# A change to a kernel

A Trainium2 kernel in raw Bass. Each change is traced through the code before it is run; then its result is given, and at the end why.

## The inputs

From the reference program:

~~~python
D_MODEL = 1024
BATCH = 1
SEQ = 128
DEPTH = 1
DEC_BATCH = 1
DEC_SEQ = 512
PAST_LEN = 128
GRID_W = 64
MLSTM_WIDTH = 1024
MLSTM_HEADS = 4
MLSTM_HEAD_DIM = MLSTM_WIDTH // MLSTM_HEADS
MLSTM_CHUNK = 64
S5_WIDTH = 512
S5_GROUP = 16
S5_GROUPS = S5_WIDTH // S5_GROUP
S5_STATE = 64
N_EXPERTS = 16
EXPERT_FF = 1536
CAPACITY_FACTOR = 2
N_DIRS = 2
N_MOD = 6
EPS = 1e-6
IN_SPLITS = [MLSTM_WIDTH, 2 * MLSTM_WIDTH, 3 * MLSTM_WIDTH, 4 * MLSTM_WIDTH,
             4 * MLSTM_WIDTH + 4 * MLSTM_HEADS,
             4 * MLSTM_WIDTH + 4 * MLSTM_HEADS + S5_WIDTH,
             4 * MLSTM_WIDTH + 4 * MLSTM_HEADS + S5_WIDTH + D_MODEL]
IN_COLS = 4 * MLSTM_WIDTH + 4 * MLSTM_HEADS + S5_WIDTH + 2 * D_MODEL
kernel_name = "hybrid_mlstm_s5_ec_diffusion_step"
~~~

The reference program's inputs, by name, type and shape:

~~~text
x_prompt: float32 [1, 128, 1024]
x_sample: float32 [1, 512, 1024]
state_mlstm_C: float32 [1, 1, 2, 4, 256, 256]
state_mlstm_n: float32 [1, 1, 2, 4, 256]
state_mlstm_m: float32 [1, 1, 2, 4]
state_s5_re: float32 [1, 1, 2, 32, 64]
state_s5_im: float32 [1, 1, 2, 32, 64]
c: float32 [1, 1024]
c_ctx: float32 [1024]
w_ada: float32 [1, 1024, 6144]
b_ada: float32 [1, 6144]
norm_mix: float32 [1, 1024]
norm_ffn: float32 [1, 1024]
w_in: float32 [1, 1024, 6672]
b_gate: float32 [1, 4, 4]
head_norm: float32 [1, 4, 256]
s5_a_re: float32 [1, 2, 32, 64]
s5_a_im: float32 [1, 2, 32, 64]
s5_log_dt: float32 [1, 2, 32]
s5_b_re: float32 [1, 32, 64, 16]
s5_b_im: float32 [1, 32, 64, 16]
s5_c_re: float32 [1, 2, 32, 16, 64]
s5_c_im: float32 [1, 2, 32, 16, 64]
s5_d: float32 [1, 512]
w_glu: float32 [1, 512, 512]
b_glu: float32 [1, 512]
w_pA: float32 [1, 1024, 1024]
w_pB: float32 [1, 512, 1024]
w_out: float32 [1, 1024, 1024]
w_router: float32 [1, 1024, 16]
b_router: float32 [1, 16]
w_e1: float32 [1, 16, 1024, 1536]
w_e3: float32 [1, 16, 1024, 1536]
w_e2: float32 [1, 16, 1536, 1024]
norm_final: float32 [1024]
~~~

## The kernel

This version passes the check below. Parts that the changes do not touch are left out, as marked.

~~~python
from contextlib import ExitStack
import numpy as np
import concourse.bass as bass
from concourse import mybir
F32 = mybir.dt.float32
F32R = mybir.dt.float32r
U32 = mybir.dt.uint32
I32 = mybir.dt.int32
ALU = mybir.AluOpType
ACT = mybir.ActivationFunctionType
AX = mybir.AxisListType
P = 128
D = 1024
KD = D // P
LAT, CTX = 512, 128
TOK = LAT + CTX
TH = TOK // 2
NT = TOK // P
H, DH = 4, 256
MW = H * DH
# ... lines 21 to 30 left out
NRAW = 3
NG, TJ, NJ = 4, 32, 3
# ... lines 33 to 40 left out
NSLOT = 3
# ... lines 42 to 49 left out
        self.eng, self.sem, self.n = eng, sem, 0
# ... lines 51 to 54 left out
def program(nc, ar, out):
    with ExitStack() as ctx:
        def sb(name, shape, dt=F32, stack=None):
            return (stack or ctx).enter_context(nc.sbuf_tensor(name, shape, dt))
        sems = {}
        def sem(name):
            if name not in sems:
                sems[name] = ctx.enter_context(nc.semaphore(name))
            return sems[name]
# ... lines 64 to 69 left out
        PS = [ctx.enter_context(nc.psum_tensor(f"bank{i}", [P, 512], F32)) for i in range(8)]
        par = sb("par", [P, PC_N])
        consts = sb("consts", [P, 3, P])
        ident, mask_f, mask_b = consts[:, 0, :], consts[:, 1, :], consts[:, 2, :]
# ... lines 74 to 77 left out
        xT = sb("xT", [P, KD, TOK])
        h_high = nc.alloc_sbuf_tensor_at("h_high", [P, KD, TOK], F32R, offset=xT_at)
# ... lines 80 to 85 stand in the diff
        gtab = spent[:, NT * E:NT * E + 2 * NRAW * KD].rearrange("p (w j k) -> p w j k", w=2, j=NRAW)
        hT_at = nc.sbuf_base
# ... lines 88 to 94 left out
        spare = place[:, 2 * NSLOT:3 * NRAW].rearrange("p x n -> p (x n)")
# ... lines 96 to 114 left out
        UNITS = 18
        def chunk_end(c):
            return UNITS * (c // 4) + ((4, 8, 13, 18)[c % 4] if c < 4 * H else (4, 6)[c - 4 * H])
# ... lines 118 to 121 left out
        def chunk_of(memory, c):
            if c < 4 * H:
                x, n, at = memory[:, 2 * (c % 4 // 2):2 * (c % 4 // 2) + 2], 512, 256 * (c % 2)
            else:
                x, n, at = memory[:, 0:2], 384, 256 * (c % 2)
            return x.rearrange("p x n -> p (x n)")[:, 0:KD * n].rearrange("p (k n) -> p k n", k=KD)[:, :, at:min(at + 256, n)]
# ... lines 128 to 151 left out
        landed, before, per_slot, last_in = [], [], [0] * (NSLOT + 1), [None] * (NSLOT + 1)
# ... lines 153 to 194 left out
        def act_ada(act, c, bank):
            act.wait_ge(sem("ada_done"), c + 1)
            act.activation(adar[:, c % 2, :], PS[bank][:, :], ACT.Copy).then_inc(sem("ada_row"), 1)
# ... lines 198 to 256 left out
        def act_modulate(act, n, dst, ks=range(KD)):
            for k in ks:
# ... lines 259 to 261 left out
                act.activation(dst[:, k, 0:LAT], sq[:, k % 2, 0:LAT], ACT.Identity,
                               scale=gain[:, n, k, 0:1], bias=modT[:, 24 * n + k, 0:1])
                act.activation(dst[:, k, LAT:TOK], sq[:, k % 2, LAT:TOK], ACT.Identity,
                               scale=gain[:, n, k, 1:2],
                               bias=modT[:, 24 * n + k, 1:2]).then_inc(sem("modulated"), 1)
# ... lines 267 to 287 left out
        with ExitStack() as st:
# ... lines 289 to 319 left out
            def _(act):
# ... lines 321 to 326 left out
                a(act.activation(t5[:, 0, :], s5p[:, 2, :], ACT.Exp))
                act.wait_ge(sem("s5_step"), 1)
                a(act.activation(t5[:, 3, :], t5[:, 1, :], ACT.Exp))
                act.activation(rho[:], t5[:, 1, :], ACT.Exp, scale=float(L)).then_inc(sem("s5_curve"), 1)
                act.wait_ge(sem("s5_step"), 2)
                a(act.activation(t5[:, 4, :], t5[:, 2, :], ACT.Sin))
                act.activation(t5[:, 5, :], t5[:, 2, :], ACT.Sin, scale=0.5).then_inc(sem("s5_curve"), 1)
# ... lines 334 to 355 left out
            def _(dve):
# ... lines 357 to 407 left out
                dve.tensor_reduce(sel4[:], ident.rearrange("p (g x) -> p x g", g=4)[:, 0:16, :], AX.X,
# ... lines 409 to 441 left out
        CB = W[:, 0, 0:2048].rearrange("p (r g x) -> p r g x", r=2, g=QG)
# ... lines 443 to 448 stand in the diff
            sp.wait_ge(sem(f"u_out{m % 2}"), 16 * (m // 2 + 1))
# ... lines 450 to 486 left out
        with ExitStack() as st:
# ... lines 488 to 533 left out
            def _(act):
                a = chain(act, "act")
                act.wait_ge(sem("gate_abs"), 1)
                a(act.activation(gt, gt, ACT.Exp, scale=-1.0))
                act.activation(gt, gt, ACT.Ln, bias=1.0).then_inc(sem("gate_ln"), 1)
                def out_u(m):
# ... lines 540 to 543 left out
                    act.activation(dst[:, 0:JL, :], PS[2 + m % 2][:, :].rearrange("p (j i) -> p j i", i=L), ACT.Copy)
                    act.activation(dst[:, JL:J, :], PS[4 + m % 2][:, 0:CTX].rearrange("p (j i) -> p j i", i=L),
                                   ACT.Copy).then_inc(sem("u_copied"), 1)
# ... lines 547 to 594 left out
        with ExitStack() as st:
# ... lines 596 to 598 left out
            CAo = spare[:, 4096:6144].rearrange("p (r g x) -> p r g x", r=2, g=QG)
# ... lines 600 to 602 left out
            T = sb("T", [P, QG, P], F32, st)
# ... lines 604 to 731 left out
            def _(act):
# ... lines 733 to 736 left out
                def turned_coefficients(q, r):
                    for b in range(2):
                        act.wait_ge(sem("cb_turned"), 4 * q + 2 * r + b + 1)
                        act.activation(CT[:, r, 4 * b:4 * b + 4, :].rearrange("p g j -> p (g j)"),
                                       PS[2 + b][:], ACT.Copy).then_inc(sem("ct_copied"), 1)
                def additions(q, r):
                    if q and r == 0:
                        act.wait_ge(sem("xp_copied"), q)
                    for b in range(2):
# ... lines 746 to 748 left out
                        act.activation(V[F, r, gg, 1:JL + 1], src[F, :, 0:JL], ACT.Copy)
                        act.activation(V[F, r, gg, JL + 2:NS_], src[F, :, JL:J], ACT.Copy)
                        act.activation(V[B, r, gg, 1:JL + 1], src[B, :, 0:JL][:, :, ::-1], ACT.Copy)
                        act.activation(V[B, r, gg, JL + 2:NS_], src[B, :, JL:J][:, :, ::-1],
                                       ACT.Copy).then_inc(sem("v_copied"), 1)
# ... lines 754 to 756 left out
                for d in range(2):
                    act.activation(R[:, 2 + d, 0:LAT], negM[:, d, 0:LAT], ACT.Exp, bias=gpar[:, 4 + d:5 + d])
                    ins = act.activation(R[:, 4 + d, :], cum[:, d, :], ACT.Exp, scale=-1.0)
# ... lines 760 to 762 left out
                for q in range(NQ):
# ... lines 764 to 766 left out
                    for x in range(4):
                        act.activation(Kt[:, x:QG:4, :],
                                       PS[6][32 * x:32 * x + GC, 0:2 * (2 * L - 1) * GC].rearrange("p (s n) -> p s n", s=2),
                                       ACT.Copy).then_inc(sem("lags_copied"), 1)
# ... lines 771 to 775 left out
                    for r in range(2):
                        dst = CAo[:, r].rearrange("p g (i c) -> p g i c", c=GC)
                        act.activation(dst[F], CA[F, r, :, 1:L + 1, :], ACT.Copy)
                        ins = act.activation(dst[B], CA[B, r, :, 0:L, :], ACT.Copy)
# ... lines 780 to 789 left out
                    for b in range(2):
                        act.wait_ge(sem("s5_y_done"), 2 * q + b + 1)
                        c0 = (QG * q + 4 * b) * GC
                        act.activation(zC[:, :, c0:c0 + 4 * GC].rearrange("p i (g c) -> p g i c", c=GC),
                                       PS[b][0:J, :].rearrange("p (g i c) -> p g i c", g=4, i=L),
                                       ACT.Copy).then_inc(sem("z_copied"), 1)
# ... lines 796 to 799 left out
            def _(dve):
# ... lines 801 to 803 left out
                for q in range(NQ):
# ... lines 805 to 833 left out
                    v(dve.tensor_tensor(kd[:], bc(s5d[:, g].unsqueeze(2), [GC, QG, GC]),
                                        bc(ident[0:GC, 0:GC].unsqueeze(1), [GC, QG, GC]), ALU.mult))
# ... lines 836 to 882 left out
        haT = spare[:, 0:KD * TOK].rearrange("p (k t) -> p k t", k=KD)
        with ExitStack() as st:
            qk = sb("qk", [P, 2, 4, TOK], F32, st)
            vt = sb("vt", [P, 2, NT, DH + 1], F32, st)
            og = sb("og", [P, 2, NT, DH], F32, st)
            PW = LAT * 5 // 2 + CTX
            Pm = sb("Pm", [P, 2, PW], F32, st)
            negMd = sq
            Qs = rsb[:, 0:2 * (DH + 1)].rearrange("p (b n) -> p b n", b=2)
            nd = sb("nd", [P, 2, DH + 1], F32, st)
            rr = sb("rr", [P, 2], F32, st)
            hacc = sb("hacc", [P, NT, DH], F32, st)
            junk = sb("junk", [P, DH], F32, st)
# ... lines 896 to 904 stand in the diff
            wgl = qk[:, 1].rearrange("p m t -> p (m t)")[:, 0:4 * SW].rearrange("p (k n) -> p k n", k=4)
# ... lines 906 to 912 stand in the diff
                sp.dma_start(wgl.rearrange("p k n -> p (k n)"), ar["w_glu"]).then_inc(sem("wglu_in"), 16)
                sp.dma_start(wr[:].rearrange("p k e -> p (k e)"), ar["w_router"]).then_inc(sem("wr_in"), 16)
                load_weights(sp, CH_H + 2)
                for h in range(H):
# ... lines 917 to 919 left out
                    for d in range(2):
                        sp.dma_start(C0[:, 2 * d:2 * d + 2, :], Cn[h, d]).then_inc(sem("c0_in"), 16)
                    load_weights(sp, CH_H + 2 * h + 4)
                load_weights(sp, CH_M + NSLOT)
# ... lines 924 to 938 stand in the diff
            @block.tensor
            def _(pe):
                def bank_free(u):
                    if u >= 3:
                        pe.wait_ge(sem("proj_copied"), u - 2)
                def turn_z(b):
                    if b >= 4:
                        pe.wait_ge(sem("z_in"), b - 3)
                    for i in range(4):
                        mm = pe.transpose(PS[4 + b % 4][:, i * J:(i + 1) * J],
                                          zC[:, 4 * (b % 2) + i, (b // 2) * P:(b // 2 + 1) * P], ident[0:J, 0:J])
# ... lines 950 to 976 left out
                def project_tokens(c, u):
                    pe.wait_ge(sem("split_low"), KD + c + 1)
                    high, low = chunk_high(c), chunk_low(c)
                    for t in range(NT):
                        bank_free(u)
                        tt = slice(t * P, (t + 1) * P)
                        for k in range(KD):
                            pe.matmul(PS[u % 3][:, 0:DH], h_high[:, k, tt], high[:, k, :], start=(k == 0), stop=False)
                            pe.matmul(PS[u % 3][:, 0:DH], h_high[:, k, tt], low[:, k, :], start=False, stop=False)
                            mm = pe.matmul(PS[u % 3][:, 0:DH], h_low[:, k, tt], high[:, k, :], start=False,
# ... lines 987 to 989 left out
                def proj_qk(h):
                    project_features(4 * h, UNITS * h)
                    project_features(4 * h + 1, UNITS * h + 4)
                def proj_vo(h):
                    project_tokens(4 * h + 2, UNITS * h + 8)
                    project_tokens(4 * h + 3, UNITS * h + 13)
# ... lines 996 to 1002 stand in the diff
                        pe.wait_ge(sem("glu_sig"), 4)
# ... lines 1004 to 1008 left out
                    pe.wait_ge(sem("proj_copied"), UNITS * h + 8)
                    for s in range(NT):
# ... lines 1011 to 1014 left out
                        for k in range(2):
                            if s < 4:
                                mm = pe.matmul(PS[6 + s % 2][:, :], qk[:, b, 2 + k, s * P:(s + 1) * P],
                                               qk[:, b, k, 0:LAT], start=(k == 0), stop=(k == 1))
                            else:
                                mm = pe.matmul(PS[5][:, 2 * P:3 * P], qk[:, b, 2 + k, LAT:TOK],
                                               qk[:, b, k, LAT:TOK], start=(k == 0), stop=(k == 1))
                        mm.then_inc(sem("scores_done"), 1)
                def values(h):
                    b = h % 2
                    pe.wait_ge(sem("p_ready"), NT * (h + 1))
                    pe.wait_ge(sem("proj_copied"), UNITS * h + 13)
                    if h == 0:
                        pe.wait_ge(sem("sel_ready"), 2)
                    pe.wait_ge(sem("c0_in"), 32 * (h + 1))
                    for n in range(10):
# ... lines 1031 to 1033 left out
                        if t < 4:
                            for k in range(2):
                                pe.matmul(PS[6 + d][:, 0:DH + 1], qk[:, b, k, t * P:(t + 1) * P],
# ... lines 1037 to 1040 left out
                        for s in ss:
# ... lines 1042 to 1044 left out
                                o = OFF[d][s] + (t - s if d == 0 else t) * P
                            mm = pe.matmul(PS[3 + d][:, 0:DH + 1], Pm[:, d, o:o + P], vt[:, b, s, :],
# ... lines 1047 to 1057 stand in the diff
                        for f in range(2):
                            for t in range(n):
# ... lines 1060 to 1072 stand in the diff
                    glu(m)
                pe.wait_ge(sem("split_low"), KD)
                proj_qk(0)
                proj_vo(0)
                for h in range(H):
# ... lines 1078 to 1080 left out
                    else:
                        project_features(4 * H, UNITS * H)
# ... lines 1083 to 1085 left out
                    else:
                        project_features(4 * H + 1, UNITS * H + 4)
                    turn(h)
            @block.scalar
            def _(act):
                a = chain(act, "act")
                def glu_sigmoid(m):
# ... lines 1093 to 1096 left out
                    act.activation(sg[:, m % 2, 0:LAT], PS[4 + m % 2][:, :], ACT.Sigmoid, bias=b)
                    act.activation(sg[:, m % 2, LAT:TOK], PS[6 + m % 2][:, 0:CTX], ACT.Sigmoid,
                                   bias=b).then_inc(sem("glu_sig"), 1)
                def round_weights(c):
                    if c < NCH:
                        have_weights(act, chunk_piece(c))
                        if c >= 2:
# ... lines 1104 to 1109 stand in the diff
                        act.wait_ge(sem("units_done"), u + 1)
                        act.activation(qk[:, h % 2, m, t], PS[u % 3][:, 0:TH], ACT.Copy,
                                       scale=DH ** -0.5 if m < 2 else 1.0).then_inc(sem("proj_copied"), 1)
                        if j % 4 == 0:
                            round_weights(4 * h + j // 4 + 1)
                def out_vo(h):
                    for j in range(2 * NT):
                        u = UNITS * h + 8 + j
                        act.wait_ge(sem("units_done"), u + 1)
                        if j < NT:
                            act.activation(vt[:, h % 2, j, 0:DH], PS[u % 3][:, 0:DH],
                                           ACT.Copy).then_inc(sem("proj_copied"), 1)
                        else:
                            act.activation(og[:, h % 2, j - NT, :], PS[u % 3][:, 0:DH],
                                           ACT.Sigmoid).then_inc(sem("proj_copied"), 1)
# ... lines 1125 to 1130 stand in the diff
                        act.activation(qk[:, 0, j // 2, j % 2 * TH:(j % 2 + 1) * TH], PS[u % 3][:, 0:TH],
                                       ACT.Sigmoid).then_inc(sem("proj_copied"), 1)
                        if j == 0:
                            round_weights(NCH - 1)
                def decays(h):
                    act.wait_ge(sem("negmd_ready"), h + 1)
                    for s in range(NT):
                        for d in range(2):
                            col = colT[:, s, d, h:h + 1]
# ... lines 1140 to 1146 stand in the diff
                            ins = act.activation(Pm[:, d, dg:dg + P], negMd[:, d, s * P:(s + 1) * P], ACT.Exp, bias=col)
                            if d == 0 and s < 3:
                                ins = act.activation(Pm[:, d, o + P:o + (4 - s) * P], PS[3][:, (s + 1) * P:LAT],
                                                     ACT.Exp, bias=col)
                            if d == 1 and s > 0:
                                ins = act.activation(Pm[:, d, o:o + s * P], PS[4][:, 0:s * P], ACT.Exp, bias=col)
                        ins.then_inc(sem("decay_ready"), 1)
                def inter(h):
                    for n in range(8):
# ... lines 1156 to 1159 left out
                        act.activation(Qs[:, d, :], PS[6 + d][:, 0:DH + 1], ACT.Copy,
                                       scale=colT[:, t, 2 + d, h:h + 1]).then_inc(sem("inter_ready"), 1)
# ... lines 1162 to 1164 left out
                def finish(h):
                    for r, bank in enumerate((5, 3, 4)):
                        act.wait_ge(sem("h_turned"), 3 * h + r + 1)
                        w = 256 if r < 2 else P
                        for f in range(2):
# ... lines 1170 to 1180 stand in the diff
                    act.activation(h_high[:, k, :], hT[:, k, :], ACT.Copy).then_inc(sem("split_high"), 1)
                round_weights(0)
# ... lines 1183 to 1203 left out
            def _(dve):
# ... lines 1205 to 1209 left out
                def weigh(h):
                    dve.wait_ge(sem("m_spread"), h + 1)
                    for d, mask in enumerate((mask_f, mask_b)):
                        dve.tensor_tensor(negMd[:, d, 0:LAT].rearrange("p (s t) -> p s t", s=4),
                                          PS[3 + d][:, :].rearrange("p (s t) -> p s t", s=4),
                                          bc(mask.unsqueeze(1), [P, 4, P]), ALU.add)
                        ins = dve.tensor_tensor(negMd[:, d, LAT:TOK], PS[5][:, d * P:(d + 1) * P], mask, ALU.add)
# ... lines 1217 to 1229 left out
                def combine(h):
                    for n in range(10):
                        t, d = n // 2, n % 2
                        dve.wait_ge(sem("pv_done"), 10 * h + n + 1)
                        if t < 4:
                            dve.wait_ge(sem("inter_ready"), 8 * h + n + 1)
                            dve.tensor_tensor(nd[:, d, :], PS[3 + d][:, 0:DH + 1], Qs[:, d, :],
                                              ALU.add).then_inc(sem("nd_ready"), 1)
                        else:
                            dve.tensor_copy(nd[:, d, :], PS[3 + d][:, 0:DH + 1]).then_inc(sem("nd_ready"), 1)
# ... lines 1240 to 1242 left out
                        v(dve.scalar_tensor_tensor(rr[:], nd[:, :, DH], -1.0, nd[:, :, DH], ALU.mult, ALU.max))
# ... lines 1244 to 1246 left out
                        v(dve.tensor_scalar(x, nd[:, 0, 0:DH], rr[:, 0:1], None, ALU.mult))
                        v(dve.scalar_tensor_tensor(x, nd[:, 1, 0:DH], rr[:, 1:2], x, ALU.mult, ALU.add))
                        dve.wait_ge(sem("proj_copied"), UNITS * h + 13 + t + 1)
                        v(dve.tensor_tensor(x, x, og[:, h % 2, t, :], ALU.mult))
                        v(dve.scalar_tensor_tensor(junk[:], x, 1.0, x, ALU.mult, ALU.mult, accum_out=ssq[:, t:t + 1]))
                def finish(h):
                    v(dve.tensor_scalar(ssq[:], ssq[:], 1.0 / DH, EPS, ALU.mult, ALU.add))
# ... lines 1254 to 1256 left out
                        ins = dve.tensor_scalar(hacc[:, t, :], hacc[:, t, :], rs5[:, t:t + 1], None, ALU.mult)
                    ins.then_inc(sem("hn_ready"), 1)
# ... lines 1259 to 1268 stand in the diff
                    dve.tensor_copy(dst, PS[4 + b % 4][:, 0:4 * J].rearrange("p (i j) -> p i j", i=4)
                                    ).then_inc(sem("z_in"), 1)
# ... lines 1271 to 1280 left out
                dve.memset(vt[:, :, :, DH:DH + 1], 1.0).then_inc(sem("sel_ready"), 1)
# ... lines 1282 to 1296 left out
                dve.tensor_copy(negM_parts[64:64 + H], rest).then_inc(sem("sel_ready"), 1)
# ... lines 1298 to 1313 left out
        ring_tail = []
        def ring(n):
# ... lines 1316 to 1318 left out
            return ring_tail[0][:, s - len(SLOTS), :]
# ... lines 1320 to 1323 left out
        def load_piece(sp, n):
            name, e, c = moe_pieces[n]
            sp.dma_start(ring(n), ar["w_e" + name[1]][e, c]).then_inc(sem(f"part_in{n % NR}"), 16)
        with ExitStack() as st:
# ... lines 1328 to 1353 left out
            def _(sp):
# ... lines 1355 to 1369 left out
                for n in range(3):
                    load_piece(sp, n)
                sp.wait_ge(sem("parts_ready"), ends["O0"])
                load_piece(sp, 3)
                sp.wait_ge(sem("parts_ready"), ends["O1"])
                load_piece(sp, 4)
            @block.tensor
            def _(pe):
# ... lines 1378 to 1429 left out
                for n, (rows, width, at) in enumerate(((hT[:, 5, :], E, 0), (hT[:, 6, :], 1, NT * E))):
                    pe.wait_ge(sem("presum" if n == 0 else "squares"), 4 if n == 0 else 2 * KD + 1)
                    for t in range(NT):
                        pe.matmul(PS[5][:, at + width * t:at + width * t + width], rows[:, t * P:(t + 1) * P],
                                  pick[:, 0:width], start=True, stop=True)
            @block.scalar
            def _(act):
                for n, (kind, m, k) in enumerate(steps):
# ... lines 1438 to 1443 left out
                    act.activation(a_h[:, n % RING, :], a_raw, ACT.Copy)
                    act.activation(w_h[:, n % RING, 0:width], w_raw, ACT.Copy).then_inc(sem("high_ready"), 1)
# ... lines 1446 to 1456 left out
                act.activation(hT[:, 6, 0:LAT], PS[2][:, :], ACT.Copy)
                act.activation(hT[:, 6, LAT:TOK], PS[3][:, 0:CTX], ACT.Copy).then_inc(sem("squares"), 1)
            @block.gpsimd
            def _(pool):
# ... lines 1461 to 1463 left out
                for w, table in ((0, gain[:, 1]), (1, modT[:, 24:32, :])):
                    for g in range(NG):
                        for b in range(4):
                            to, at = slice(TJ * g, TJ * g + TJ), slice(TJ * b, TJ * b + TJ)
                            for s, j in ((0, slice(0, 2)), (1, slice(2, 3))):
                                v(pool.tensor_copy(gtab[to, w, j, b:KD:4],
                                                   bc(table[at, 2 * g:2 * g + 2, s].unsqueeze(1), [TJ, j.stop - j.start, 2])))
# ... lines 1471 to 1479 left out
            def _(dve):
# ... lines 1481 to 1510 left out
                for n in range(len(steps)):
# ... lines 1512 to 1516 left out
                    if n == 2:
                        dve.wait_ge(sem("shift_done"), 1)
                        for s in range(2):
                            ins = dve.tensor_scalar(cdiag[:, s, :], ident[0:E, 0:E], PS[7][0:E, s:s + 1], float(D),
# ... lines 1521 to 1548 left out
        gvr = sb("gvr", [P, NJ, E], F32, moe)
        gidx = sb("gidx", [CAP, E], I32, moe)
        gidxc = sb("gidxc", [CAPC, 1], I32, moe)
        gidx4 = sb("gidx4", [P, NJ, E], I32, moe)
        ring_tail.append(sb("ring_tail", [P, NR - len(SLOTS), PIECE], F32, moe))
# ... lines 1554 to 1567 left out
        topv = sb("topv", [E, NJ, NG, TJ], F32, moe)
        topf = sb("topf", [E, NJ, NG, TJ], F32, moe)
        gcol = sb("gcol", [P, 1], F32, moe)
        rows = hT[:].rearrange("p k t -> p (k t)")
        xe = sb("xe", [P, 2, NJ, D // NG], F32, moe)
        ys = rows[0:CAP, 2 * D:4 * D].rearrange("p (b d) -> p b d", b=2)
        x = rows[:, 0:2 * NJ * KD * TJ].rearrange("p (b j k c) -> p b j k c", b=2, j=NJ, k=KD)
        h2q = ar["h2"].rearrange("t (q d) -> (t q) d", q=NG)
        sl = sq[:].rearrange("p a b -> p (a b)")[:, 0:NJ * FC].rearrange("p (j f) -> p j f", j=NJ)
        hid = xflat[:, 1536:1536 + NJ * FC].rearrange("p (j f) -> p j f", j=NJ)
        hidT = xflat[:, 2688:2688 + 2 * NJ * FC].rearrange("p (b j f) -> p b j f", b=2, j=NJ)
# ... lines 1579 to 1584 left out
        def x2_row(t):
            return xrow[:, t, :] if t < 2 else ring_tail[0][:, 4, (t - 2) * D:(t - 1) * D]
        def scaled_row(t):
# ... lines 1588 to 1594 stand in the diff
                if t:
                    sp.wait_ge(sem("pool_step"), 3 + t)
# ... lines 1597 to 1612 stand in the diff
            v(pool.memset(topf[:], 0.0))
            for g in range(NG):
# ... lines 1615 to 1617 left out
            for t in range(1, NT):
                pool.wait_ge(sem("row_taken"), RAW_AT[t])
# ... lines 1620 to 1622 left out
        def route_tensor(pe):
            def turn_x2(t):
                if t >= 2:
                    pe.wait_ge(sem("row_taken"), RAW_AT[t - 2])
                for k in range(KD):
# ... lines 1628 to 1633 stand in the diff
            for t in range(NT):
# ... lines 1635 to 1642 stand in the diff
                    for b in range(2):
                        o = 256 * s + P * b
# ... lines 1645 to 1650 stand in the diff
                mm = pe.transpose(PS[5][:, E * j:E * j + E], topf[:, j].rearrange("e g t -> e (g t)"), ident[0:E, 0:E])
            mm.then_inc(sem("route_turned"), 1)
            for j in range(NJ):
                pe.matmul(PS[4][TJ * j:TJ * j + TJ, 0:E], topf[:, j, 0, :], ident[0:E, 0:E], start=True, stop=True)
            pe.wait_ge(sem("route_step"), 6)
            for j in range(NJ):
# ... lines 1657 to 1662 stand in the diff
                if t == 0:
                    for x in range(2):
                        ins = act.activation(scaled_row(t)[:, x * 512:(x + 1) * 512], PS[X2_BANK[t] + x][:, :], ACT.Copy,
                                             scale=rsc[:, t:t + 1])
                    ins.then_inc(sem("row_taken"), 1)
# ... lines 1668 to 1673 stand in the diff
            act.activation(rs[:, 0:1], meanw[:, 0:1], ACT.Exp)
            act.wait_ge(sem("route_step"), 2)
# ... lines 1676 to 1681 stand in the diff
            act.wait_ge(sem("pool_step"), 3)
            spread_g = lambda ap: bc(ap.unsqueeze(1), [E, NG, CAPC])
# ... lines 1684 to 1692 stand in the diff
            dve.reciprocal(rsc[:], rsc[:]).then_inc(sem("route_step"), 1)
            v(dve.memset(PS[4][64:96, P:2 * P], -1.0))
# ... lines 1695 to 1733 left out
            dve.tensor_scalar(gidx4[:].rearrange("p j e -> p (j e)"), PS[5][:, 0:NJ * E], 4.0, gcol[:, 0:1], ALU.mult,
                              ALU.add).then_inc(sem("gidx_ready"), 1)
            dve.wait_ge(sem("route_turned"), 4)
            dve.tensor_copy(gvr[:].rearrange("p j e -> p (j e)"), PS[4][:, E:(NJ + 1) * E])
            dve.tensor_copy(gidxc[:], PS[4][CAPL:CAP, E - 1:E])
            dve.tensor_copy(gidx[:], PS[4][0:CAP, 0:E]).then_inc(sem("gidx_ready"), 1)
        def experts_sync(sp):
            for n in range(AHEAD_MOE, len(moe_pieces)):
                sp.wait_ge(sem("piece_used"), n - NR + 1)
                load_piece(sp, n)
        def experts_gpsimd(pool):
            def gather(e):
                if e >= 2:
                    pool.wait_ge(sem("x_turned"), e - 1)
                for j in range(NJ):
# ... lines 1749 to 1778 left out
        def experts_tensor(pe):
            def have_piece(n):
                pe.wait_ge(sem(f"part_in{n % NR}"), parts_before(n % NR) + 16 * (n // NR + 1))
            def up(name, e, bank):
                for c in range(4):
# ... lines 1784 to 1786 left out
                    for k in range(2):
                        for j in range(NJ):
# ... lines 1789 to 1795 left out
            def down(e):
# ... lines 1797 to 1800 left out
                for js in ((0,), (1,), (2,)) if last else (range(NJ),):
# ... lines 1802 to 1814 left out
                        if not last:
                            mm.then_inc(sem("piece_used"), 1)
# ... lines 1817 to 1822 stand in the diff
                    pe.wait_ge(sem("silu_ready"), e)
                up("w1", e, 0)
# ... lines 1825 to 1830 left out
        def experts_scalar(act):
            for e in range(E):
# ... lines 1833 to 1835 left out
                for j in range(NJ):
# ... lines 1837 to 1839 left out
        def experts_vector(dve):
            v = chain(dve, "dve")
            def take_y(e):
                if e >= 2:
                    dve.wait_ge(sem(f"y_out{e % 2}"), 16 * (e // 2))
                for j in range(NJ):
# ... lines 1846 to 1860 left out
                    if j == NJ - 1 or (e + 1 == E and j == 1):
                        ins.then_inc(sem("y_ready"), 1)
            def turn_x(e):
                dve.wait_ge(sem(f"xe_in{e % 2}"), 16 * NJ * (e // 2 + 1))
# ... lines 1865 to 1868 left out
                gw_, sh_ = (bc(gtab[:, w].rearrange("p j k -> p (j k)").unsqueeze(2), [P, NJ * KD, TJ]) for w in range(2))
# ... lines 1870 to 1874 left out
            for e in range(E):
# ... lines 1876 to 1881 left out
                for j in range(NJ):
# ... lines 1883 to 1892 left out
        def end_sync(sp):
# ... lines 1894 to 1900 left out
                sp.dma_start(mt[:, t, :], ar["moe"][t * P:(t + 1) * P, :]).then_inc(sem(f"part_in{t}"), 16)
            for t in range(NT):
# ... lines 1903 to 1910 stand in the diff
                act.activation(rs[:, t:t + 1], ss[:, t:t + 1], ACT.Sqrt).then_inc(sem("rms_row"), 1)
            act.wait_ge(sem("y_out0"), 16 * E // 2)
# ... lines 1913 to 1977 left out
def kernel(**inputs):
# ... lines 1979 to 1981 left out
    col = lambda a, n: np.asarray(a).reshape(n, P).T
# ... lines 1983 to 1986 left out
    arrays["par"] = np.concatenate([
        _feature_major(c2).reshape(P, 16), col(i["b_ada"][0], 48), col(i["norm_mix"][0], 8), col(i["norm_ffn"][0], 8),
        col(i["norm_final"], 8), col(i["head_norm"][0].reshape(-1), 8), col(i["b_glu"][0], 4),
# ... lines 1990 to 1994 left out
    at = _feature_major(_positions())
    arrays["pos"] = np.concatenate([at[:, 0:4, ::GRID_W].reshape(P, -1), at[:, 4:8, 0:GRID_W].reshape(P, -1)], 1)
# ... lines 1997 to 2005 left out
    arrays["Cn"] = np.concatenate([i["state_mlstm_C"][0, 0], i["state_mlstm_n"][0, 0][..., None]], -1)
# ... lines 2007 to 2011 left out
    arrays["w_qk"] = np.stack([_rows_of(side(C_Q, C_K, DH, h)) for h in range(H)])
    arrays["w_vo"] = np.stack([_rows_of(side(C_V, C_O, DH, h)) for h in range(H)])
# ... lines 2014 to 2027 left out
    ar = {k: nc.dram_tensor(k + "_dram", a.shape, mybir.dt.from_np(a.dtype), kind="ExternalInput").ap()
          for k, a in arrays.items()}
# ... lines 2030 to 2034 left out
    shapes = {"y": (TOK, D), "Cn": (2, H, DH, DH + 1), "m": (2, H), "s5": (2, P, GN)}
# ... lines 2036 to 2039 left out
    Cn = np.asarray(r["out_Cn"])
    s5 = np.asarray(r["out_s5"]).reshape(2, 2, SP_, GN).transpose(0, 1, 3, 2)
    full = lambda a: np.ascontiguousarray(a)[None, None]
    return (np.ascontiguousarray(y[LAT:])[None], np.ascontiguousarray(y[:LAT])[None], full(Cn[..., :DH]),
            full(Cn[..., DH]), full(np.asarray(r["out_m"])), full(s5[0]), full(s5[1]))
~~~

## The check

Each version is built for the chip and then run in the instruction-level simulator with its race detector on. The run must end, and the outputs must be finite and agree with the reference within bounds. A version can fail by a data race, a semaphore race, a deadlock, NaN or inf, wrong values, a read of memory that it has not written, or a refusal by the build. The simulator fills memory that was never written with NaN and refuses most reads of bytes that still belong to an earlier tile. The race detector takes semaphore waits and drains, with what follows from them, as order. Queue order serves between TensorE's matmuls and transposes, except in the row-tile case below; on another engine it does not order a compute instruction's write after an earlier compute instruction's read, whatever the distance. It also counts as data races, when nothing orders them, two engines on one PSUM bank and 32-partition quadrant, reads included; two matmuls from different row tiles of one tiling mode into one bank and quadrant; and two Pool instructions in which different Q7 cores both read or both write the same 16 partitions, the cores being counted from each operand's start partition. A wait on an engine's compute instruction covers its earlier compute instructions. Most reads of SBUF or PSUM bytes last written under another tensor's name are refused, padding included.

## Change 1, to the kernel above

~~~diff
--- before.py
+++ after.py
@@ -80,6 +80,7 @@
         rsb = sb("rsb", [P, TOK])
         sq = sb("sq", [P, 2, TOK])
         gpar = sb("gpar", [H, 6])
+        wk = sb("wk", [P, H, 2])
         wr = sb("wr", [P, KD, E])
         spent = wr[:].rearrange("p k e -> p (k e)")
         cst = spent[:, 0:NT * E].rearrange("p (t e) -> p t e", t=NT)
@@ -443,6 +444,7 @@
         CT = W[:, 0, 2048:4096].rearrange("p (r g x) -> p r g x", r=2, g=QG)
         t8 = hbT[:].rearrange("p a b -> p (a b)")[:, 0:2 * QG * (L + 1) * GC].rearrange("p (x g m) -> p x g m", x=2, g=QG)
         ud = ar["u"].rearrange("(m g c) (i j) -> m i c g j", m=4, c=GC, i=L)
+        kept = ar["u"].rearrange("(p h) t -> p h t", h=H)
         def turn_u(sp, m):
             sp.wait_ge(sem("u_copied"), m + 1)
             sp.dma_start(ar["u"][m * P:(m + 1) * P, :], sq[:, m % 2, :]).then_inc(sem(f"u_out{m % 2}"), 16)
@@ -896,9 +898,6 @@
             ssq = sb("ssq", [P, NT], F32, st)
             rs5 = sb("rs5", [P, NT], F32, st)
             C0 = sb("C0", [P, 4, DH + 1], F32, st)
-            wk = sb("wk", [P, 2], F32, st)
-            kw = spare[:, KD * TOK:KD * TOK + 2 * DH].rearrange("p (d n) -> p d n", d=2)
-            Co = sb("Co", [P, 4, DH + 1], F32, st)
             sel_at = 2 * NSLOT * 2048 + KD * TOK + 2 * DH
             selH = place_r[:].rearrange("p x n -> p (x n)")[0:96, sel_at:sel_at + H * P].rearrange("p (h n) -> p h n", h=H)
             zT = Pm[:].rearrange("p d n -> p (d n)")[:, 0:4 * TOK].rearrange("p (m t) -> p m t", m=4)
@@ -906,7 +905,6 @@
             sg = vt[:, 1].rearrange("p t n -> p (t n)")[:, 0:2 * TOK].rearrange("p (b t) -> p b t", b=2)
             block = st.enter_context(nc.Block())
             Cn = ar["Cn"].rearrange("d h (k p) n -> h d p k n", p=P)
-            Cout = out["Cn"].rearrange("d h (k p) n -> h d p k n", p=P)
             OFF = {0: [0, 512, 896, 1152], 1: [0, 128, 384, 768]}
             @block.sync
             def _(sp):
@@ -924,15 +922,14 @@
                 sp.wait_ge(sem("proj_copied"), UNITS * H + 2 * (NU - NU_S5))
                 sp.dma_start(ar["gates"][NU - 1], qk[:, 0, NU - 1 - NU_S5, :]
                              ).then_inc(sem("gate_last"), 16)
-                sp.wait_ge(sem("co_ready"), 4 * H)
-                for d in range(2):
-                    sp.dma_start(Cout[H - 1, d], Co[:, 2 * d:2 * d + 2, :]).then_inc(sem("c_last"), 16)
             @block.gpsimd
             def _(pool):
-                for h in range(H - 1):
-                    pool.wait_ge(sem("co_ready"), 4 * (h + 1))
-                    for d in range(2):
-                        pool.dma_start(Cout[h, d], Co[:, 2 * d:2 * d + 2, :]).then_inc(sem("c_out"), 16)
+                pool.wait_ge(sem("sel_ready"), 1)
+                for h in range(H):
+                    pool.wait_ge(sem("proj_copied"), UNITS * h + 13)
+                    pool.dma_start(kept[:, h, 0:DH].rearrange("p (k t) -> p k t", k=2),
+                                   qk[:, h % 2, 2:4, LAT:TOK]).then_inc(sem("kept_out"), 16)
+                    pool.dma_start(kept[:, h, DH:2 * DH + 1], vt[:, h % 2, 4, :]).then_inc(sem("kept_out"), 16)
                 for u in range(NU_S5, NU - 1):
                     pool.wait_ge(sem("proj_copied"), UNITS * H + 2 * (u - NU_S5) + 2)
                     pool.dma_start(ar["gates"][u], qk[:, 0, u - NU_S5, :]).then_inc(sem(f"gate_out{u % 2}"), 16)
@@ -996,7 +993,6 @@
                 def scores(h):
                     b = h % 2
                     if h:
-                        pe.wait_ge(sem("co_ready"), 4 * h)
                         pe.wait_ge(sem("ha_ready"), 3 * h)
                     else:
                         pe.wait_ge(sem("sel_ready"), 1)
@@ -1047,11 +1043,6 @@
                                            start=(s == ss[0]), stop=(s == ss[-1]))
                         mm.then_inc(sem("pv_done"), 1)
                 def turn(h):
-                    b = h % 2
-                    pe.wait_ge(sem("proj_copied"), UNITS * (h + 1) + (16 if h + 1 < H else 4))
-                    for k in range(2):
-                        mm = pe.transpose(PS[0][:, k * P:(k + 1) * P], qk[:, b, 2 + k, LAT:TOK], ident)
-                    mm.then_inc(sem("k_turned"), 1)
                     pe.wait_ge(sem("hn_ready"), h + 1)
                     for r, bank in enumerate((5, 3, 4)):
                         n = 2 if r < 2 else 1
@@ -1060,13 +1051,6 @@
                                 o = (f * n + t) * P
                                 mm = pe.transpose(PS[bank][:, o:o + P], hacc[:, 2 * r + t, f * P:(f + 1) * P], ident)
                         mm.then_inc(sem("h_turned"), 1)
-                    pe.wait_ge(sem("kw_ready"), h + 1)
-                    for n in range(4):
-                        d, k = n // 2, n % 2
-                        if n >= 2:
-                            pe.wait_ge(sem("co_ready"), 4 * h + n - 1)
-                        pe.matmul(PS[6 + k][:, 0:DH + 1], kw[:, d, k * P:(k + 1) * P], vt[:, b, 4, :], start=True,
-                                  stop=True).then_inc(sem("c_done"), 1)
                 for b in range(8):
                     turn_z(b)
                 for m in range(4):
@@ -1104,6 +1088,8 @@
                             act.wait_ge(sem("units_done"), chunk_end(c - 2))
                         act.activation(chunk_high(c), chunk_raw(c), ACT.Copy).then_inc(sem("split_high"), 1)
                 def out_qk(h):
+                    if h >= 2:
+                        act.wait_ge(sem("kept_out"), 32 * (h - 1))
                     for j in range(8):
                         m, t = j // 2, slice(j % 2 * TH, (j % 2 + 1) * TH)
                         u = UNITS * h + j
@@ -1125,6 +1111,7 @@
                         if j % NT == 0:
                             round_weights(4 * h + j // NT + 3)
                 def out_gate(first, last):
+                    act.wait_ge(sem("kept_out"), 32 * (H - 1))
                     for j in range(first, last):
                         u = UNITS * H + j
                         act.wait_ge(sem("units_done"), u + 1)
@@ -1140,7 +1127,7 @@
                             if s == 4:
                                 act.activation(Pm[:, d, PW - CTX:PW], negMd[:, d, LAT:TOK], ACT.Exp, bias=col)
                                 at = TOK - 1 if d == 0 else LAT
-                                ins = act.activation(wk[:, d:d + 1], negMd[:, d, at:at + 1], ACT.Exp, bias=col)
+                                ins = act.activation(wk[:, h, d:d + 1], negMd[:, d, at:at + 1], ACT.Exp, bias=col)
                                 continue
                             o = OFF[d][s]
                             dg = o if d == 0 else o + s * P
@@ -1170,11 +1157,6 @@
                             ins = act.activation(haT[:, 2 * h + f, r * 256:r * 256 + w], PS[bank][:, f * w:(f + 1) * w],
                                                  ACT.Copy, scale=par[:, PC_HN + 2 * h + f:PC_HN + 2 * h + f + 1])
                         ins.then_inc(sem("ha_ready"), 1)
-                    if h:
-                        act.wait_ge(sem("c_out"), 32 * h)
-                    for n in range(4):
-                        act.wait_ge(sem("c_done"), 4 * h + n + 1)
-                        act.activation(Co[:, n, :], PS[6 + n % 2][:, 0:DH + 1], ACT.Copy).then_inc(sem("co_ready"), 1)
                 act.wait_ge(sem("gate_out0"), 16 * 7)
                 act.wait_ge(sem("gate_out1"), 16 * 6)
                 for k in range(KD):
@@ -1259,10 +1241,6 @@
                     if h + 1 < H:
                         split_weights(4 * h + 7)
                         split_weights(4 * h + 8)
-                    dve.wait_ge(sem("k_turned"), h + 1)
-                    for d in range(2):
-                        ins = dve.tensor_scalar(kw[:, d, :], PS[0][:, 0:2 * P], wk[:, d:d + 1], None, ALU.mult)
-                    ins.then_inc(sem("kw_ready"), 1)
                 for b in range(8):
                     dve.wait_ge(sem("z_turned"), b + 1)
                     dst = zT[:, b // 2, :].rearrange("p (j i) -> p i j", i=L)[:, 4 * (b % 2):4 * (b % 2) + 4, :]
@@ -1588,7 +1566,17 @@
             return rows[:, t * D:(t + 1) * D]
         X2_BANK = (2, 6, 2, 6, 2)
         RAW_AT = (2, 3, 4, 5, 6)
+        kv = ring_tail[0][:, 3, 0:H * (2 * DH + 1)].rearrange("p (h n) -> p h n", h=H)
+        kw = [ring_tail[0][:, 3, 2052:2564], ring_tail[0][:, 2, 2056:2568]]
+        Co = ring_tail[0][:, 2, 0:2056].rearrange("p (b n f) -> p b n f", b=2, n=4)
+        Cout = out["Cn"].rearrange("d h (k p) n -> h d p k n", p=P)
         def route_sync(sp):
+            def store_memory(h):
+                sp.wait_ge(sem("co_ready"), 4 * h + 4)
+                for d in range(2):
+                    sp.dma_start(Cout[h, d], Co[:, h % 2, 2 * d:2 * d + 2, :]).then_inc(sem("c_out"), 16)
+            sp.wait_ge(sem("kept_out"), 32 * H)
+            sp.dma_start(kv, kept[:, :, 0:2 * DH + 1]).then_inc(sem("kv_in"), 16)
             for n in (5, 6):
                 load_piece(sp, n)
             for t in range(NT):
@@ -1597,16 +1585,21 @@
                 else:
                     sp.wait_ge(sem("row_taken"), 1)
                 sp.dma_start(ar["h2"][t * P:(t + 1) * P, :], scaled_row(t)).then_inc(sem("h2_out"), 16)
-            load_piece(sp, 7)
             sp.wait_ge(sem("x2_turned"), NT)
             sp.dma_start(nfin, ar["nfin"]).then_inc(sem("nfin_in"), 16)
-            sp.wait_ge(sem("xe_in0"), 16 * NJ)
-            load_piece(sp, 8)
             sp.wait_ge(sem("row_taken"), RAW_AT[-1])
             for t in range(NT):
                 sp.dma_start(ar["moe"][t * P:(t + 1) * P, :], x2_row(t)).then_inc(sem("xrow_out"), 16)
+            for h in range(2):
+                store_memory(h)
+            sp.wait_ge(sem("xe_in0"), 16 * NJ)
             sp.wait_ge(sem("xrow_out"), 16 * NT)
             load_piece(sp, 9)
+            for h in range(2, H):
+                store_memory(h)
+            sp.wait_ge(sem("c_out"), 32 * H)
+            for n in (7, 8):
+                load_piece(sp, n)
         def route_gpsimd(pool):
             v = chain(pool, "pool")
             pool.memset(topv[:], 0.0)
@@ -1628,6 +1621,21 @@
                     mm = pe.transpose(PS[X2_BANK[t] + k // 4][:, (k % 4) * P:(k % 4 + 1) * P],
                                       xT[:, k, t * P:(t + 1) * P], ident)
                 mm.then_inc(sem("x2_turned"), 1)
+            def turn_keys(h):
+                if h:
+                    pe.wait_ge(sem("kw_ready"), h)
+                else:
+                    pe.wait_ge(sem("kv_in"), 16)
+                for k in range(2):
+                    mm = pe.transpose(PS[3][:, k * P:(k + 1) * P], kv[:, h, k * P:(k + 1) * P], ident)
+                mm.then_inc(sem("k_turned"), 1)
+            def memory(h):
+                pe.wait_ge(sem("kw_ready"), h + 1)
+                for n in range(4):
+                    if 4 * h + n >= 2:
+                        pe.wait_ge(sem("co_ready"), 4 * h + n - 1)
+                    pe.matmul(PS[7 * (n % 2)][:, 0:DH + 1], kw[h % 2][:, n * P:(n + 1) * P], kv[:, h, DH:2 * DH + 1],
+                              start=True, stop=True).then_inc(sem("c_done"), 1)
             turn_x2(0)
             turn_x2(1)
             pe.wait_ge(sem("route_step"), 3)
@@ -1635,8 +1643,12 @@
                 o = TJ * (t // 2)
                 mm = pe.matmul(PS[4][o:o + TJ, (t % 2) * P:(t % 2 + 1) * P], lgp[:, t, :], ident, start=True, stop=True)
             mm.then_inc(sem("route_turned"), 1)
-            for t in range(2, NT):
-                turn_x2(t)
+            turn_x2(2)
+            turn_keys(0)
+            turn_x2(3)
+            turn_keys(1)
+            turn_x2(4)
+            memory(0)
             pe.wait_ge(sem("lg_exp"), 3)
             for g in range(NG):
                 for s in range(2):
@@ -1645,6 +1657,7 @@
                         mm = pe.matmul(PS[1][TJ * g:TJ * g + TJ, o:o + P], spread[:, 2 * g + b, s, :], ident,
                                        start=True, stop=True)
             mm.then_inc(sem("route_turned"), 1)
+            memory(1)
             pe.wait_ge(sem("route_step"), 5)
             pe.wait_ge(sem("lg_exp"), 5)
             for j in range(NJ):
@@ -1657,6 +1670,10 @@
                 mm = pe.transpose(PS[4][:, E + E * j:2 * E + E * j], topv[:, j].rearrange("e g t -> e (g t)"),
                                   ident[0:E, 0:E])
             mm.then_inc(sem("route_turned"), 1)
+            turn_keys(2)
+            turn_keys(3)
+            memory(2)
+            memory(3)
         def route_scalar(act):
             def take_x2(t):
                 act.wait_ge(sem("x2_turned"), t + 1)
@@ -1668,6 +1685,20 @@
                 for x in range(2):
                     ins = act.activation(x2_row(t)[:, x * 512:(x + 1) * 512], PS[X2_BANK[t] + x][:, :], ACT.Copy)
                 ins.then_inc(sem("row_taken"), 1)
+            def weigh_keys(h):
+                act.wait_ge(sem("k_turned"), h + 1)
+                if h >= 2:
+                    act.wait_ge(sem("c_done"), 4 * h - 4)
+                for d in range(2):
+                    ins = act.activation(kw[h % 2][:, d * DH:(d + 1) * DH], PS[3][:, 0:DH], ACT.Copy, scale=wk[:, h, d:d + 1])
+                ins.then_inc(sem("kw_ready"), 1)
+            def take_memory(h):
+                if h >= 2:
+                    act.wait_ge(sem("c_out"), 32 * (h - 1))
+                for n in range(4):
+                    act.wait_ge(sem("c_done"), 4 * h + n + 1)
+                    act.activation(Co[:, h % 2, n, :], PS[7 * (n % 2)][:, 0:DH + 1], ACT.Copy
+                                   ).then_inc(sem("co_ready"), 1)
             act.wait_ge(sem("route_step"), 1)
             act.activation(rsc[:], rsc[:], ACT.Sqrt).then_inc(sem("lg_exp"), 1)
             act.wait_ge(sem("lg_exp"), 1)
@@ -1676,6 +1707,8 @@
             act.activation(lg[:], lg[:], ACT.Exp).then_inc(sem("lg_exp"), 1)
             for t in range(NT):
                 take_x2(t)
+                if t in (2, 3):
+                    weigh_keys(t - 2)
             act.activation(spread[:], bc(modT[:, 40:48, :].unsqueeze(3), [P, KD, 2, TJ]), ACT.Copy
                            ).then_inc(sem("lg_exp"), 1)
             act.wait_ge(sem("route_step"), 4)
@@ -1684,9 +1717,15 @@
             act.activation(topv[:, 2, :, 0:CAPC], spread_g(partv[64:64 + E, 0:CAPC]), ACT.Copy).then_inc(sem("lg_exp"), 1)
             act.activation(topf[:, 2, :, 0:CAPC], spread_g(parti[64:64 + E, 0:CAPC]), ACT.Copy,
                            bias=float(LAT)).then_inc(sem("lg_exp"), 1)
+            take_memory(0)
             act.wait_ge(sem("route_turned"), 2)
             act.activation(gate2.rearrange("p s d -> p (s d)"), PS[1][:, :], ACT.Copy
                            ).then_inc(sem("lg_exp"), 1)
+            take_memory(1)
+            weigh_keys(2)
+            weigh_keys(3)
+            take_memory(2)
+            take_memory(3)
         def route_vector(dve):
             v = chain(dve, "dve")
             v(dve.tensor_scalar(rsc[:], PS[5][:, NT * E:NT * E + NT], EPS, None, ALU.add))
@@ -1817,6 +1856,7 @@
                     if last:
                         mm.then_inc(sem("piece_used"), 1)
             pe.wait_ge(sem("lg_exp"), 6)
+            pe.wait_ge(sem("co_ready"), 4 * H)
             for e in range(E):
                 pe.wait_ge(sem("x_turned"), e + 1)
                 if e:
@@ -1903,8 +1943,6 @@
                 sp.wait_ge(sem("y_done"), t + 1)
                 sp.dma_start(out["y"][t * P:(t + 1) * P, :], mt[:, t, :]).then_inc(sem("out_done"), 16)
             sp.wait_ge(sem("out_done"), 16 * NT)
-            sp.wait_ge(sem("c_out"), 32 * (H - 1))
-            sp.wait_ge(sem("c_last"), 32)
         def end_scalar(act):
             def root(t):
                 act.wait_ge(sem("ms_inverse"), t + 1)
~~~

### Trace

1. The hunks in order.
   - `wk` becomes `[P, H, 2]` in the outer scope.
   - `kept` views DRAM `ar["u"]` as `(p h) t`.
   - The mLSTM block loses `kw`, `Co` and `Cout`.
   - SP there loses the `c_last` stores. Pool's `c_out` stores give way to two `kept_out` DMAs per head.
   - PE `scores` loses a `co_ready` wait. `turn` loses the key transposes (PS[0]) and the memory matmuls (PS[6], PS[7]).
   - ACT `out_qk` and `out_gate` gain `kept_out` waits, `decays` writes `wk[:, h, d]`, and `finish` loses the `Co` copies. DVE loses `kw`.
   - The route phase gains `kv`, `kw` and `Co` in ring_tail slots 2 and 3. SP loads `kv`, stores `Co`, and moves pieces 7 and 8 to the end.
   - PE gains `turn_keys` (PS[3]) and `memory` (PS[0], PS[7]). ACT gains `weigh_keys` and `take_memory`.
   - The experts' PE waits `co_ready` 16. `end_sync` loses its `c_out` and `c_last` waits.

2. Sizes. `kv` fills 4*513 = 2052 floats of slot 3, and `kw[0]` ends at 2564. `Co` fills 2*4*257 = 2056 of slot 2, and `kw[1]` ends at 2568. `x2_row(4)` reaches 3*1024 = 3072 in slot 4, so PIECE is at least 3072 and all of this fits. `wk` now holds 8 floats a partition, a small growth.

3. Is `kept` fully written before `kv` reads it? The first DMA writes columns 0:256 of each head's rows and the second writes 256:513. `sp.wait_ge(sem("kept_out"), 32 * H)` waits for 128, the full total of eight DMAs, and `kv_in` follows. The width 513 is below the 640-token row of `u`. Closed by that wait.

4. Does the first copy see finished data? Pool waits `UNITS * h + 13`. Units 0–7 are qk and 8–12 are the five v tiles, so 13 copies cover k and v. The column of ones is incremented as `sel_ready`, and Pool waits 1. If that memset is the first increment, it is covered; lines 1271–1280 are not shown.

5. `kept_out` reuse. For h = 2, ACT waits 32 before writing `qk[:, 0]`. Pool issues head 0 after `proj_copied` 13 and head 1 after 31, with no `kept_out` wait between them. ACT reaches 31 in `out_vo(1)`, which precedes `out_qk(2)`. At the wait, four DMAs may therefore be outstanding, and 32 can be made up partly of head 1's increments. The Trainium skill's DMA page says that two in-flight DMAs sharing a semaphore can fill each other's count, and that nothing orders DMAs across the 16 engines. So head 0's read of `qk` is not strictly ordered before the overwrite. This is a weakness in the code; in time, head 0's copy probably ends long before.

6. `c_out` has the same shape. `take_memory(2)` waits 32, while SP issues `store_memory(0)` and `store_memory(1)` back to back. Head 1's stores can supply part of that 32 while `Co[:, 0]` is still being read. For h = 3 the wait is 64, and head 2's stores come only after `co_ready` 12. That increment can precede the wait, so the same ambiguity remains.

7. PSUM banks in the route phase. `X2_BANK = (2, 6, 2, 6, 2)`, and the transpose goes to `PS[X2_BANK[t] + k // 4]` with k = 0..7. Row tile 2 thus fills PS[2] (k 0–3) and PS[3] (k 4–7), then increments `x2_turned` to 3. ACT reads both: `PS[X2_BANK[t] + x][:, :]` for x = 0, 1.

8. `turn_keys(0)` is next on PE. Its only wait is `pe.wait_ge(sem("kv_in"), 16)`. It writes `PS[3][:, k * P:(k + 1) * P]`, columns 0–255 of the bank that holds x2 features 512–767. Could an earlier wait cover ACT's read? `turn_x2(2)` waited `row_taken` RAW_AT[0] = 2, which is tile 0's copies, not tile 2's. `row_taken` 4, from `take_x2(2)`, is first awaited in `turn_x2(4)`. ACT starts `take_x2(2)` after `x2_turned` 3, and nothing delays PE meanwhile. `kv_in` comes from SP's first DMA of the phase, so it may well be in already. A PE write and an ACT read of PS[3], in all four quadrants, are unordered. The overwritten columns would also spoil x2.

9. More of the same kind.
   - `turn_x2(4)` waits `row_taken` 4 and writes PS[3], while ACT's `weigh_keys(1)` still has to read PS[3] for `turn_keys(1)`. No `kw_ready` 2 wait precedes it.
   - `memory(0)` with n = 1 writes PS[7], which holds tile 3's upper half. `kw_ready` 1 comes before `take_x2(3)` on ACT, so it does not cover that read either.

10. Could the phase stop instead? PE's `memory(0)` n = 2 needs `co_ready` 1, and ACT gets there after `route_step` 4. PE has already given `route_turned` 1, on which the routing depends as far as shown; DVE's middle lines are left out. `memory(1)` n = 2 needs `co_ready` 5, after ACT's `route_turned` 2 wait. PE increments that before `memory(1)`. `weigh_keys(2)` needs `k_turned` 3 and `c_done` 4, both given. No cycle appears.

11. Ring reuse. Pieces 7 and 8 load after `c_out` reaches 128, so the last `Co` reads are over, and with them the matmuls on `kv` and `kw`. Final stores are covered by the same full count. In `end_sync`, dropping `c_out` loses nothing.

12. Ranking. Steps 5 and 6 leave shared counts that might be reported as a semaphore race, the first in the earlier block, though only some schedules would show it. Step 8 is firm on the printed lines: PE overwrites PS[3] with keys while ACT has yet to copy x2 tile 2 out of it, and no wait orders the two. The forecast is a data race on a PSUM bank.

Verdict before the run: it fails with a data race (chance of passing: 4 in 100).

### Result

The version failed with a semaphore race.

~~~text
SemaphoreRace: Activation (I-4993) waits for semaphore $181 kept_out >= 32, which can be met by Pool (I-2420) (incremented it to 16), Pool (I-2421) (incremented it to 32) and also by Pool (I-2423) (incremented it to 48), Pool (I-2424) (incremented it to 64): on hardware the wait may pass after either.
~~~

## Trying a fix

Step 5 found it: `kept_out >= 32` in `out_qk(2)` wants head 0's I-2420 and I-2421 (16, 32), but head 1's I-2423 and I-2424 (48, 64) can fill it. Issuing heads one after another cures this and step 6's `c_out`; waits close steps 8 and 9.

~~~diff
--- before.py
+++ after.py
@@ -928,4 +928,6 @@
                 for h in range(H):
                     pool.wait_ge(sem("proj_copied"), UNITS * h + 13)
+                    if h:
+                        pool.wait_ge(sem("kept_out"), 32 * h)
                     pool.dma_start(kept[:, h, 0:DH].rearrange("p (k t) -> p k t", k=2),
                                    qk[:, h % 2, 2:4, LAT:TOK]).then_inc(sem("kept_out"), 16)
@@ -1112,5 +1114,5 @@
                             round_weights(4 * h + j // NT + 3)
                 def out_gate(first, last):
-                    act.wait_ge(sem("kept_out"), 32 * (H - 1))
+                    act.wait_ge(sem("kept_out"), 32 * H)
                     for j in range(first, last):
                         u = UNITS * H + j
@@ -1574,4 +1576,6 @@
             def store_memory(h):
                 sp.wait_ge(sem("co_ready"), 4 * h + 4)
+                if h:
+                    sp.wait_ge(sem("c_out"), 32 * h)
                 for d in range(2):
                     sp.dma_start(Cout[h, d], Co[:, h % 2, 2 * d:2 * d + 2, :]).then_inc(sem("c_out"), 16)
@@ -1645,7 +1649,9 @@
             mm.then_inc(sem("route_turned"), 1)
             turn_x2(2)
+            pe.wait_ge(sem("row_taken"), RAW_AT[2])
             turn_keys(0)
             turn_x2(3)
             turn_keys(1)
+            pe.wait_ge(sem("kw_ready"), 2)
             turn_x2(4)
             memory(0)
~~~

Each head's two DMAs now start only after the earlier heads' full count, so every multiple of 32 names complete heads; no semaphore is added. `out_gate` waits for all four heads, so head 3's reads also end inside that block. `row_taken` 4 and `kw_ready` 2 free PS[3] and PS[7], and neither needs a later PE instruction. Left-out lines, such as other users of the ring slots, remain the risk. Chance of passing: 77 in 100.

The patched version passed the check.

The run confirms that the patched version has no race the check reports; it was not run on a chip. The patch cures the fault. It gives up the overlap of the `kept_out` copies of different heads and that of the `c_out` stores, and `out_gate` now also waits for head 3, although its writes to `qk[:, 0]` need only 96. No run tested the `c_out`, `row_taken` or `kw_ready` waits alone, so they are not proven.

## Why change 1 failed

The message names the fault, and the Trainium skill's DMA page says how one DMA's increments can fill another's count. An increment that a wait did not count but that can fill its count is safe only when ordered after the wait or after the counted increments; head 1's were ordered after neither. Before the change, ACT waited for `c_out` at `32 * h` before giving head h's `co_ready`. By that page a chip can be harmed too: ACT could overwrite `qk[:, 0]` mid-copy. No chip run shows this.

The trace in hindsight. Step 5 found the fault, with the right counts, but called it "a weakness in the code", and step 12 ranked it down because "only some schedules would show it". That assumed the checker needs a bad schedule. It asks whether different increments can meet a wait, and the printed `kept_out` lines give that answer on any schedule. The wait also stands in the mLSTM block, ahead of every route instruction, so the forecast should have been a semaphore race.

Step 6 describes the same fault on `c_out`, which the patched version orders in the same way. The bank conflicts of steps 8 and 9 hold on the printed waits, but no run reported them. The patched version has none of them: it waits for `row_taken` 4 before the first keys go to PS[3], and for `kw_ready` 2 before `turn_x2(4)` and `memory(0)`.

To carry over. When a change lets several DMA groups share one semaphore and a consumer waits for a partial total, check that the next group cannot be issued before the earlier group's full count. If it can, and its increments are not ordered after that wait either, count a semaphore race as certain, however far apart the groups seem in time.
